# A change to a kernel

A Trainium2 kernel in Tile. Each change is traced through the code before it is run; then its result is given, and at the end why.

## The inputs

From the reference program:

~~~python
D_MODEL = 1024
BATCH = 1
SEQ = 256
DEPTH = 2
N_MEM = 256
N_MIXERS = 2
D_MIX = D_MODEL
ML_HEADS = 4
ML_HEAD_DIM = 192
ML_WIDTH = ML_HEADS * ML_HEAD_DIM
ML_CHUNK = 64
RG_WIDTH = 768
RG_BLOCKS = 8
RG_BLOCK_DIM = RG_WIDTH // RG_BLOCKS
RG_CONV = 4
RG_C = 8.0
XA_HEADS = 4
XA_HEAD_DIM = 64
XA_WIDTH = XA_HEADS * XA_HEAD_DIM
PEER_HEADS = 8
PEER_KEYS = 128
PEER_EXPERTS = PEER_KEYS * PEER_KEYS
PEER_HALF = 128
PEER_QDIM = 2 * PEER_HALF
PEER_TOPK = 16
PEER_TOK_BLOCK = 128
DN_ALPHA = (2 * DEPTH) ** 0.25
DN_BETA = (8 * DEPTH) ** -0.25
LN_EPS = 1e-5
N_A = (DEPTH + 1) // 2
N_B = DEPTH // 2
ML_IN = 4 * ML_WIDTH + 2 * ML_HEADS + XA_WIDTH
RG_IN = 2 * RG_WIDTH + XA_WIDTH
kernel_name = "hybrid_mlstm_rglru_peer_deepnorm"
~~~

The reference program's inputs, by name, type and shape:

~~~text
x: float32 [1, 256, 1024]
mem: float32 [1, 256, 1024]
mlstm_w_in: float32 [1, 1024, 3336]
mlstm_b_gates: float32 [1, 8]
mlstm_norm_g: float32 [1, 768]
rglru_w_in: float32 [1, 1024, 1792]
rglru_conv_w: float32 [1, 4, 768]
rglru_conv_b: float32 [1, 768]
rglru_w_a: float32 [1, 8, 96, 96]
rglru_b_a: float32 [1, 768]
rglru_w_x: float32 [1, 8, 96, 96]
rglru_b_x: float32 [1, 768]
rglru_lam: float32 [1, 768]
xattn_w_kv: float32 [2, 1024, 512]
w_out: float32 [2, 1024, 1024]
ln1_g: float32 [2, 1024]
ln1_b: float32 [2, 1024]
peer_w_q: float32 [2, 1024, 2048]
peer_subkeys: float32 [2, 2, 128, 128]
peer_u: float32 [2, 16384, 1024]
peer_v: float32 [2, 16384, 1024]
ln2_g: float32 [2, 1024]
ln2_b: float32 [2, 1024]
~~~

## The kernel

This version passes the check below. Parts that the changes do not touch are left out, as marked.

~~~python
import math
from contextlib import ExitStack
import concourse.bass as bass
import concourse.tile as tile
from concourse import mybir
F32 = mybir.dt.float32
F32R = mybir.dt.float32r
F16 = mybir.dt.float16
I32 = mybir.dt.int32
U32 = mybir.dt.uint32
AF = mybir.ActivationFunctionType
ALU = mybir.AluOpType
AX = mybir.AxisListType
PSUM = bass.MemoryType.PSUM
DRAM = bass.MemoryType.DRAM
P = 128
D = 1024
T = 256
DT = 8
ALPHA = 4.0 ** 0.25
EPS = 1e-5
GSCALE = 32768.0
N0 = 48
NS = T // 4
NH = P - N0
NEG = -1.0e30
SENT = -3.0e38
RAW_BUFS, HL_BUFS = 5, 3
POOL_COLS = 512
HALF_COLS = 384
NJ = 96
SIDE, MID, OVER = 16, 20, 16
B_BEG, A_END, COLS = SIDE, SIDE + MID + 1, 2 * SIDE + MID + 1
NC = P - NJ + COLS
LEAD = 9
SLOTS = 4
BIG = 4096.0
SKEW = 3
LIST_US, BURST = 1.5, 4
MEM_STEP, MEM_AT = 9, 14
STEP_US = 3.05
LATE = 3
EXTRA = 3
MIX_COLS = 0
GAP = 64
CAND = [(0, 1, 16, 0), (1, 1, 8, 16), (2, 1, 5, 24), (3, 1, 4, 29), (4, 1, 3, 33), (5, 3, 2, 36), (8, 8, 1, 42)]
NCAND = 50
ROWS = [(16, 16), (24, 8), (29, 5), (33, 4), (36, 3), (38, 2), (40, 2), (42, 2)]
TAIL0 = 42
LO, HI, ALL = slice(0, 64), slice(64, 128), slice(0, 128)
def value_order(kept):
    short = list(range(B_BEG)) + list(range(A_END, COLS))
    both = list(range(B_BEG, A_END))
    cols, n, ns = [], COLS, len(short)
    for k in range(n):
        more = (k + 1) * ns // n > k * ns // n
        cols.append((short if more else both).pop(0))
    dense = list(range(NJ, P))
    head, mid, tail = dense[:LEAD], dense[LEAD:-kept], dense[-kept:]
    out = [(c, None) for c in head]
    n, nd = len(mid) + COLS, len(mid)
    for k in range(n):
        if (k + 1) * nd // n > k * nd // n:
            out.append((mid.pop(0), None))
        else:
            out.append((None, cols.pop(0)))
    return out + [(c, None) for c in tail]
def blocks(col):
    return (0, 1) if col is None or B_BEG <= col < A_END else (0,) if col < B_BEG else (1,)
KMAP = [[(0, 0, ALL)], [(0, 1, LO), (1, 1, HI)], [(1, 0, ALL)], [(2, 0, ALL)], [(2, 1, LO), (3, 1, HI)], [(3, 0, ALL)]]
class Trunk:
    def __init__(self, ctx, tc, A, out):
        self.ctx, self.tc, self.nc, self.A, self.out = ctx, tc, tc.nc, A, out
        pool = lambda name, bufs=1, **k: ctx.enter_context(tc.tile_pool(name=name, bufs=bufs, **k))
        self.xp = pool("xp")
        self.const = pool("const")
        self.raw = pool("raw", RAW_BUFS)
# ... lines 78 to 80 left out
        self.rows = pool("rows", 1, space=DRAM).tile([1 + NJ * P, T], F32, name="rows")
        self.slots = []
        self.items = []
        self.order = [value_order(HL_BUFS + (EXTRA if layer else 0)) for layer in range(2)]
        self.vrow = None
        self.flip = False
        self.sides = []
        self.n_load = self.n_split = self.n_got = self.n_flight = 0
        self.kept = {}
        self.loaded, self.split = {}, {}
    def bank(self):
        return self.ps.tile([P, 512], F32, name="bank")
    def copy(self, dst, src, scale=1.0):
        self.flip = not self.flip
        if self.flip:
            self.nc.scalar.activation(dst, src, AF.Copy, scale=scale)
        elif scale == 1.0:
            self.nc.vector.tensor_copy(dst, src)
        else:
            self.nc.vector.tensor_scalar(dst, src, scale, None, op0=ALU.mult)
    def add(self, ap, n, dest=None, keep=None, cuts=1):
        self.items.append((ap, n, dest, keep, [slice(i * n // cuts, (i + 1) * n // cuts) for i in range(cuts)]))
    def pump(self, upto):
        nc = self.nc
        upto = min(upto, len(self.items))
        while self.n_split < upto:
# ... lines 107 to 116 left out
            elif dest is None:
                h = self.hl.tile([P, D], F32R, name="wH")[:, :n]
                l = self.hl.tile([P, D], F32R, name="wL")[:, :n]
# ... lines 120 to 141 left out
            else:
                self.slots.append(home)
            self.load(len(self.items))
    def load(self, upto):
        while self.n_load < upto:
            ap, n, _, _, cuts = self.items[self.n_load]
            home = None
            if type(ap) is int and self.vrow is None:
                break
            if type(ap) is int and self.slots:
                r = home = self.slots.pop(0)
            elif self.n_flight < RAW_BUFS:
                r = self.raw.tile([P, D], F32, name="raw")[:, :n]
                self.n_flight += 1
            else:
                break
            if type(ap) is int:
                self.gather(r, self.A["v"].rearrange("l i p d -> (l i p) d"), self.vrow[:, ap:ap + 1])
            else:
                for c in cuts:
                    self.nc.sync.dma_start(r[:, c], ap[:, c])
            self.loaded[self.n_load] = r, home
            self.n_load += 1
    def gather(self, dst, table, rows):
        self.nc.gpsimd.indirect_dma_start(out=dst, out_offset=None, in_=table,
                                          in_offset=bass.IndirectOffsetOnAxis(ap=rows, axis=0))
    def release(self, *names):
        for n in names:
            del self.kept[n]
            self.n_flight -= 1
        self.load(len(self.items))
    def next(self, ahead=HL_BUFS):
        while callable(self.items[self.n_got][2]) or self.items[self.n_got][3] is not None:
            self.pump(self.n_got + 1)
            self.split.pop(self.n_got, None)
            self.n_got += 1
        i = self.n_got
        self.pump(i + ahead)
        self.n_got += 1
        self.tick()
        return self.split.pop(i)
    def beside(self, gen):
        self.sides.append(gen)
    def tick(self):
        for g in list(self.sides):
            if next(g, self) is self:
                self.sides.remove(g)
    def finish_sides(self):
        while self.sides:
            self.tick()
    pool_cols = MIX_COLS
    chained = False
    cast_dve = False
    def mm3(self, out, sH, sL, mH, mL, start, stop):
        mm = self.nc.tensor.matmul
        mm(out, sH, mH, start=start, stop=False, skip_group_check=True)
        mm(out, sH, mL, start=False, stop=False, skip_group_check=True)
        mm(out, sL, mH, start=False, stop=stop, skip_group_check=True)
    def proj_t(self, ntile, mov):
        mH, mL = mov
        banks = [self.bank() for _ in range((ntile + 1) // 2)]
        for dt in range(DT):
            h, l = self.next()
            for j in range(ntile):
                c = slice(j * P, (j + 1) * P)
                self.mm3(banks[j // 2][:, (j % 2) * T:(j % 2 + 1) * T], h[:, c], l[:, c],
                         mH[:, dt, :], mL[:, dt, :], dt == 0 and j % 2 == 0, dt == DT - 1)
        return banks
    def proj_n(self, splits, stat, order=range(DT), tail=0, hook=(-1, None)):
        sH, sL = stat
        parts = [splits, (512, 256, 256) if tail else splits]
        banks = [[self.bank() for _ in p] for p in parts]
        late = []
        def products(tt, k, late):
            t = slice(tt * P, (tt + 1) * P)
            w = parts[tt][k]
            c0 = sum(parts[tt][:k])
            for n_, dt_, (h, l) in late:
                self.mm3(banks[tt][k][:, :w], sH[:, dt_, t], sL[:, dt_, t], h[:, c0:c0 + w], l[:, c0:c0 + w],
                         n_ == 0, n_ == last[tt])
        last = (DT - 1, DT - 1 - HL_BUFS if tail else DT - 1)
# ... lines 223 to 246 left out
    def split_to(self, dH, dL, src, cast=None):
        (cast or self.nc.scalar.copy)(dH, src)
        self.nc.vector.tensor_sub(dL, src, dH.bitcast(F32))
    def fp32(self, out, lhsT, rhs, start=True, stop=True):
        self.nc.tensor.matmul(out, lhsT, rhs, start=start, stop=stop, skip_group_check=True)
    def idle(self, n):
        b = self.bank()
        for _ in range(n):
            self.nc.tensor.transpose(b[:, :P], self.ident, self.ident)
    def new_x(self):
        xHL = self.xp.tile([P, DT, 2 * T], F32R, name="xHL", tag="x")
        self.xH, self.xL = xHL[:, :, :T], xHL[:, :, T:]
    def constants(self):
        nc, A, c = self.nc, self.A, self.const
        self.new_x()
        self.x = c.tile([P, 2, D], F32, name="x")
        self.cp = c.tile([P, 6, 8], F32, name="cp")
        self.c8 = c.tile([P, 6], F32, name="c8")
        self.n8 = c.tile([P, 6], F32, name="n8")
        tmp = self.tc.tile_pool(name="setup", bufs=1)
        w = tmp.__enter__()
        ji = w.tile([P, P], I32, name="ji")
        nc.gpsimd.iota(ji, pattern=[[1, P]], base=0, channel_multiplier=-1)
        self.ident = c.tile([P, P], F32, name="ident")
        nc.vector.tensor_scalar(self.ident, ji, 0.0, None, op0=ALU.is_equal)
        fi = w.tile([P, P], I32, name="fi")
        nc.gpsimd.iota(fi, pattern=[[1, P]], base=0, channel_multiplier=0)
        self.iota2 = c.tile([P, P, 2], F16, name="iota2")
        nc.vector.tensor_copy(self.iota2, fi.unsqueeze(2).to_broadcast([P, P, 2]))
        self.tiny = c.tile([P, 1], F32, name="tiny")
        nc.vector.memset(self.tiny, 2.0e-35)
        self.eps = c.tile([P, 1], F32, name="eps")
        nc.vector.memset(self.eps, EPS)
        tmp.__exit__(None, None, None)
    def norm(self, y, last, early, fill=False):
# ... lines 282 to 286 left out
        st = self.small.tile([P, 2, 4, 6], F32, name="st", bufs=1)
        mv = self.small.tile([P, 2, 2], F32, name="mv", bufs=1)
        rs = self.small.tile([P, 2], F32, name="rs", bufs=1)
        nm = self.small.tile([P, 1], F32, name="nm", bufs=1)
        Q = 256
        def add(tt, k):
            if fine and tt and k:
                q0, n = 1 + k, 1
            else:
                q0, n = 2 * k, 2
            xs = x[:, tt, q0 * Q:(q0 + n) * Q]
            nc.vector.scalar_tensor_tensor(xs, xs, ALPHA, y[tt][k][:, :n * Q], op0=ALU.mult, op1=ALU.add)
            return tt, q0, n
        def half(tt, q0, n):
            if fine and tt:
                for q in range(q0, q0 + n):
                    nc.vector.bn_stats(st[:, tt, q, :], x[:, tt, q * Q:(q + 1) * Q])
            else:
                nc.vector.bn_stats(st[:, tt, q0 // 2, :], x[:, tt, q0 * Q:(q0 + 2) * Q])
        def stats(tt):
            n = 4 if fine and tt else 2
            nc.vector.bn_aggr(mv[:, tt, :], st[:, tt, :n].rearrange("p a b -> p (a b)"))
            nc.scalar.activation(rs[:, tt:tt + 1], mv[:, tt, 1:2], AF.Sqrt, bias=self.eps)
        def root(tt):
            nc.vector.reciprocal(rs[:, tt:tt + 1], rs[:, tt:tt + 1])
        def center(tt, q, n):
            qs = slice(q * Q, (q + n) * Q)
            xs = x[:, tt, qs]
            nc.vector.scalar_tensor_tensor(xs, xs, mv[:, tt, 0:1], g[:, qs], op0=ALU.subtract, op1=ALU.mult)
        def spread(tt, q, n):
            qs = slice(q * Q, (q + n) * Q)
            xs = x[:, tt, qs]
            nc.vector.scalar_tensor_tensor(xs, xs, rs[:, tt:tt + 1], b[:, qs], op0=ALU.mult, op1=ALU.add)
        def scale(tt, q, n):
            center(tt, q, n), spread(tt, q, n)
        def scale_beside(q, n):
            xs = x[:, 0, q * Q:(q + n) * Q]
            nc.scalar.activation(xs, xs, AF.Identity, bias=nm, scale=rs[:, 0:1])
            for p in range(q, q + n):
                qs = slice(p * Q, (p + 1) * Q)
                nc.gpsimd.tensor_mul(x[:, 0, qs], x[:, 0, qs], g[:, qs])
                nc.gpsimd.tensor_add(x[:, 0, qs], x[:, 0, qs], b[:, qs])
        def store(eng, tt, q, n):
            qs = slice(q * Q, (q + n) * Q)
            eng.dma_start(self.out[tt * P:(tt + 1) * P, qs], x[:, tt, qs])
        def turn(tt, q, n):
            p = self.bank()
            for j in range(2 * n):
                dt = 2 * q + j
                nc.tensor.transpose(p[:, j * P:(j + 1) * P], x[:, tt, dt * P:(dt + 1) * P], self.ident)
            t = slice(tt * P, (tt + 1) * P)
            ds = slice(2 * q, 2 * q + 2 * n)
            self.split_to(self.xH[:, ds, t], self.xL[:, ds, t],
                          p[:, :2 * n * P].rearrange("p (a t) -> p a t", a=2 * n))
# ... lines 341 to 372 left out
        self.pool_cols = D
        self.pump(self.n_got + 2 + (2 if early else 1))
        self.pool_cols = MIX_COLS
# ... lines 376 to 401 left out
        self.release("g", "b")
        def rest():
            yield
            turn(1, 1, 1)
            yield
            turn(0, 2, 2)
            yield
            turn(1, 2, 2)
# ... lines 410 to 429 left out
        def out():
            v4 = vb.rearrange("p (m h d) -> p m h d", m=2, h=4)
            for e in range(2):
                es = slice(e * 64, (e + 1) * 64)
                self.copy(self.kmT[es, e], kb[es, :].rearrange("p (a b) -> p a b", a=2))
                self.copy(self.vm[:, :, e::2, es], v4[:, :, e::2, :])
        return out
    def xattn_scores(self, w, xqT):
        nc = self.nc
        self.pr = [w.tile([P, 4, T], F32, name=f"pr{tt}") for tt in range(2)]
        mx = w.tile([P, 2, 4], F32, name="mx")
        sm = w.tile([P, 2, 4], F32, name="sm")
# ... lines 442 to 467 left out
    def xattn_turn(self, w, copy):
        nc = self.nc
        self.pts = []
        for h in range(4):
            p = self.bank()
            for m in range(2):
                for tt in range(2):
                    nc.tensor.transpose(p[:, m * T + tt * P:m * T + (tt + 1) * P],
                                        self.pr[tt][:, h, m * P:(m + 1) * P], self.ident)
            pT = w.tile([P, 2, T], F32, name="pT", bufs=4)
            copy(pT.rearrange("p a b -> p (a b)"), p)
            self.pts.append(pT)
    def xattn_out(self, hp):
        o = self.bank()
        for e in range(2):
            h = 2 * hp + e
            for m in range(2):
                self.fp32(o[:, :T], self.vm[:, m, h, :], self.pts[h][:, m, :], e == 0 and m == 0, e == 1 and m == 1)
        return self.mixH[:, 6 + hp, :], self.mixL[:, 6 + hp, :], o[:, :T]
    def mem_dest(self, w, m):
        self.kmT = w.tile([P, 2, 2, T], F32, name="kmT")
        self.vm = w.tile([P, 2, 4, P], F32, name="vm")
        self.nc.gpsimd.memset(self.kmT, 0.0)
        self.nc.gpsimd.memset(self.vm, 0.0)
        self.mem = (m.tile([P, DT, T], F32R, name="memH"), m.tile([P, DT, T], F32R, name="memL"))
    def flat2(self, t, k):
        return t[:, 2 * k:2 * k + 2, :].rearrange("p a b -> p (a b)")
    def mlstm_layer(self):
        nc, tc, A = self.nc, self.tc, self.A
        with ExitStack() as ctx:
            w = ctx.enter_context(tc.tile_pool(name="mix0", bufs=1))
            w.tile([P, 104], F32, name="gap0")
            self.mem_dest(w, w)
            w.tile([P, 80], F32, name="gap")
            self.mixH = w.tile([P, DT, T], F32R, name="mixH")
            self.mixL = w.tile([P, DT, T], F32R, name="mixL")
            self.extra = [(w.tile([P, D], F32R, name=f"eH{i}"), w.tile([P, D], F32R, name=f"eL{i}"))
                          for i in range(EXTRA)]
            bg = w.tile([4, 2], F32, name="bg")
            X = (self.xH, self.xL)
            self.pump(3)
            nc.sync.dma_start(bg, A["b_gates"])
            so = w.tile([P, 2, 768], F32, name="so")
            maskn = w.tile([P, P], F32, name="maskn")
# ... lines 512 to 514 left out
            kT = w.tile([P, 4, 2, T], F32, name="kT")
            nc.gpsimd.memset(kT[:, :, 1, :], 0.0)
            rt = w.tile([64, T], F32, name="rt")
            nc.gpsimd.memset(rt, 0.0)
            v1 = w.tile([P, 2, 4, 193], F32, name="v1")
            nc.gpsimd.memset(v1[:, :, :, 192:193], 1.0)
            g2 = w.tile([4, 2, T], F32, name="g2")
            gt = w.tile([4, 6, T], F32, name="gt")
            M = w.tile([4, T], F32, name="M")
            row = ctx.enter_context(tc.tile_pool(name="row", bufs=1, space=DRAM)).tile([4, T], F32, name="row")
            pw = w.tile([P, 4, 384], F32, name="pw")
            s6 = w.tile([P, 4, 6], F32, name="s6")
# ... lines 527 to 580 left out
            def keys(t0, t1):
                for tl in range(t0, t1):
                    src = kg[tl // 2][:, (tl % 2) * T:(tl % 2 + 1) * T]
                    for h, part, rows in KMAP[tl]:
                        nc.scalar.activation(kT[rows, h, part, :], src[rows], AF.Copy, scale=192.0 ** -0.5)
            self.beside(gates())
            qx = self.proj_t(8, X)
            ng = w.tile([P, 768], F32, name="ng")
# ... lines 589 to 591 left out
            qT = w.tile([P, 8, T], F32, name="qT")
# ... lines 593 to 600 left out
            ac = w.tile([P, 2, 4], F32, name="ac")
            em = w.tile([P, 2, 4], F32, name="em")
# ... lines 603 to 607 left out
            for h in range(4):
                parts = [(part, tl) for tl in range(6) for hh, part, _ in KMAP[tl] if hh == h]
                S = self.bank()
# ... lines 611 to 632 left out
            hn = w.tile([P, 2, 768], F32, name="hn")
            def head_norm():
                st = w.tile([P, 2, 4, 6], F32, name="st0")
                mv = w.tile([P, 2, 4, 2], F32, name="mv0")
                dn = w.tile([P, 2, 4], F32, name="dn")
                sc = w.tile([P, 2, 4], F32, name="sc")
                r2 = w.tile([P, 2, 4], F32, name="r2")
# ... lines 640 to 674 left out
            def turn():
                for k in range(3):
                    p = self.bank()
                    for j in range(2):
                        for tt in range(2):
                            dt = 2 * k + j
                            nc.tensor.transpose(p[:, (2 * j + tt) * P:(2 * j + tt + 1) * P],
                                                hn[:, tt, dt * P:(dt + 1) * P], self.ident)
                    self.split_to(self.flat2(self.mixH, k), self.flat2(self.mixL, k), p)
            self.proj_n((512, 512), (self.mixH, self.mixL), (6, 7, 0, 1, 2, 3, 4, 5), HL_BUFS + EXTRA, (2, turn))
    def rglru_layer(self):
        nc, tc, A = self.nc, self.tc, self.A
        with ExitStack() as ctx:
            w = ctx.enter_context(tc.tile_pool(name="mix1", bufs=1))
            w.tile([P, GAP], F32, name="gap")
            self.mixH = w.tile([P, DT, T], F32R, name="mixH")
            self.mixL = w.tile([P, DT, T], F32R, name="mixL")
            self.extra = [(w.tile([P, D], F32R, name=f"eH{i}"), w.tile([P, D], F32R, name=f"eL{i}"))
                          for i in range(EXTRA)]
            cp = self.cp
            wb = w.tile([P, 28, P], F32, name="wb")
            nc.scalar.dma_start(wb, A["rg_blk"])
            X = (self.xH, self.xL)
            c8, n8 = self.c8, self.n8
            gt = w.tile([P, 6, T], F32, name="gt")
            xqT = w.tile([P, 2, T], F32, name="xqT")
            xc = w.tile([P, 6, T], F32, name="xc")
            rr = w.tile([P, 2, 6, T], F32, name="rr")
            xctx = ctx.enter_context(ExitStack())
            xp = xctx.enter_context(tc.tile_pool(name="conv", bufs=1)).tile([P, 6, T + 4], F32, name="xp")
            nc.gpsimd.memset(xp[:, :, 0:4], 0.0)
            junk = w.tile([P, 1], F32, name="junk")
# ... lines 707 to 728 left out
            w2 = ctx.enter_context(tc.tile_pool(name="lru", bufs=1))
            aa = w2.tile([P, 6, T], F32, name="aa")
            th = w2.tile([P, 6, T], F32, name="th")
# ... lines 732 to 744 left out
            def decay(b):
                for i in (2 * b, 2 * b + 1):
                    nc.gpsimd.tensor_mul(rr[:, 1, i, :], xc[:, i, :], rr[:, 1, i, :])
                    nc.scalar.activation(aa[:, i, :], rr[:, 0, i, :], AF.Exp, scale=c8[:, i:i + 1])
                    nc.scalar.activation(th[:, i, :], rr[:, 0, i, :], AF.Tanh, scale=n8[:, i:i + 1])
                    nc.vector.tensor_mul(rr[:, 0, i, :], aa[:, i, :], aa[:, i, :])
                    nc.vector.scalar_tensor_tensor(th[:, i, :], rr[:, 0, i, :], 1.0, th[:, i, :],
                                                   op0=ALU.add, op1=ALU.mult)
            def root(b):
                nc.scalar.activation(fl(th, b), fl(th, b), AF.Sqrt, bias=self.tiny)
            def scan(b):
                nc.vector.tensor_mul(fl(th, b), fl(th, b), fl(rr[:, 1], b))
                for i in (2 * b, 2 * b + 1):
                    nc.vector.tensor_tensor_scan(aa[:, i, :], aa[:, i, :], th[:, i, :], 0.0,
                                                 op0=ALU.mult, op1=ALU.add)
            def mixed(b, cast=None):
                nc.vector.tensor_mul(fl(gt, b), fl(gt, b), fl(aa, b))
                self.split_to(fl(self.mixH, b), fl(self.mixL, b), fl(gt, b), cast)
# ... lines 763 to 812 left out
    def score(self, qT, sk, s, tt, q):
        nc = self.nc
        b = self.bank()
        for j in range(4):
            hp = 4 * q + j
            self.fp32(b[:, j * P:(j + 1) * P], qT[:, hp, tt * P:(tt + 1) * P], sk[:, hp % 2, :], True, True)
        nc.scalar.copy(s[:, 4 * q:4 * q + 4, :].rearrange("p a b -> p (a b)"), b)
    def keys16(self, w, tt, s, heads):
        sv, si, tmp = self.sv[tt], self.si[tt], self.tmp
        for h in heads:
            yield from self.top16(*[(s[:, 2 * h + p, :], sv[:, h, p, :], si[:, h, p, :], tmp[:, p, :])
                                    for p in range(2)])
    def routing(self, w, tt):
        nc = self.nc
        sv, si, tmp = self.sv[tt], self.si[tt], self.tmp
        self.pool_cols = D
        sf = w.tile([P, 8, 2, 16], F16, name="sf")
        nc.vector.tensor_copy(sf, si)
        yield 0.4
        cand = w.tile([P, 8, NCAND], F32, name="cand")
# ... lines 833 to 838 left out
        fv = w.tile([P, 8, 16], F32, name="fv")
        fi = w.tile([P, 8, 16], U32, name="fidx")
# ... lines 841 to 843 left out
        self.pool_cols = 0
        gw = w.tile([P, 8, 16], F32, name="gw")
        gsum = w.tile([P, 8], F32, name="gsum")
        nc.vector.tensor_sub(gw, fv, fv[:, :, 0:1].to_broadcast([P, 8, 16]))
        nc.scalar.activation(gw, gw, AF.Exp)
        ff = w.tile([P, P], F16, name="ff")
        nc.vector.tensor_copy(ff, fi.rearrange("p a b -> p (a b)"))
        yield 0.6
        ge = w.tile([P, 2, 8, P], F16, name="ge")
        ab = w.tile([P, 2, P], F16, name="ab")
        over = w.tile([P, P], F16, name="over")
# ... lines 855 to 864 left out
        ef = w.tile([P, 2, P], F32, name="ef")
        for z in range(2):
            eq = w.tile([P, 8, 16, 16], F16, name="eq")
# ... lines 868 to 879 left out
        ei = w.tile([P, P], I32, name="ei")
# ... lines 881 to 887 left out
        def done():
# ... lines 889 to 897 left out
            gs = w.tile([P, n, 4], F32, name="gs")
# ... lines 899 to 902 left out
    def onehots(self, j):
        nc = self.nc
        oh = self.ohp.tile([P, 3, 2, P, 2], F16, name="oh")
        pairs = lambda a: a.rearrange("p z (q t) -> p (z q) t", t=2).unsqueeze(2).to_broadcast([P, 4, P, 2])
        flat = lambda a: a.rearrange("p z q e t -> p (z q) e t")
        nc.vector.tensor_tensor(flat(oh[:, 1:3]), self.iota2.unsqueeze(1).to_broadcast([P, 4, P, 2]),
                                pairs(self.i12T[:, j]), op=ALU.is_equal)
        two = oh[:, 1].rearrange("p q e t -> p (q e t)").unsqueeze(1).to_broadcast([P, 2, 4 * P])
        nc.vector.tensor_tensor(flat(oh[:, 0:2]), two.rearrange("p z (q e t) -> p z q e t", q=2, t=2), pairs(self.gT[:, j]), op=ALU.mult)
        return oh
    def u_step(self):
        g = self.bank()
        h, l = self.next()
        for dt in range(DT):
            c = slice(dt * P, (dt + 1) * P)
            self.mm3(g[:, :T], h[:, c], l[:, c], self.xH[:, dt, :], self.xL[:, dt, :], dt == 0, dt == DT - 1)
        return g[:, :T]
    def finish(self, lo, hi, j, g, wp):
        nc = self.nc
        t0 = 4 * j
# ... lines 923 to 932 left out
        nc.vector.scalar_tensor_tensor(hi[:, :n, ts], wv[:, N0:N0 + n, :], 1.0 / GSCALE,
                                       hi[:, :n, ts], op0=ALU.mult, op1=ALU.mult)
    def gated(self, hi, j, t0, g):
        nc = self.nc
        gl = g
        nc.scalar.activation(hi[:, j, t0:], gl[:, t0:], AF.Gelu)
        if t0:
            nc.scalar.activation(gl[:, :t0], gl[:, :t0], AF.Gelu)
            nc.vector.tensor_mul(hi[:, j, :t0], hi[:, j, :t0], gl[:, :t0])
    def part_of(self, c, n, tt):
        src = self.lo[:, c:c + n] if c < N0 else self.hi[:, c - N0:c - N0 + n]
        return src[:, :, tt * P:(tt + 1) * P]
    def dump(self, c, n, tt):
        rows = self.rows
        o = rows.offset + (1 + c * P) * T + tt * P
        self.nc.scalar.dma_start(bass.AP(tensor=rows.tensor, offset=o, ap=[[T, P], [P * T, n], [1, P]]),
                                 self.part_of(c, n, tt))
    def used(self, c, tt):
        self.nc.scalar.activation(self.junk, self.part_of(c, 1, tt)[:, 0], AF.Abs,
                                  accum_out=self.marks[:, tt, c:c + 1])
    def lists(self, layer):
        nc = self.nc
        words = self.lo.rearrange("p a b -> p (a b)")
        at = [0]
        def take(*shape, dt=F32):
            n = math.prod(shape)
            w = n if dt is not F16 else (n + 1) // 2
            v = words[:, at[0]:at[0] + w]
            at[0] += w
            assert at[0] <= 16 * T
            v = v if dt is F32 else v.bitcast(dt)
            if len(shape) == 2:
                v = v.rearrange("p (a b) -> p a b", a=shape[0])
            return v
        crow, vrow, go, mA, mB = self.crow, self.vids, self.go, self.marks[:, 0], self.marks[:, 1]
        NR = 2 * SIDE + MID + OVER + 8
        O0 = SIDE + MID
        rest = O0 + OVER
        B0 = rest + 4
        ji, pi, qi = take(P, dt=I32), take(NJ, dt=I32), take(1, dt=I32)
        jv, pc, one1 = take(NJ), take(1), take(1)
        tri, one, pr = take(P, dt=F16), take(P, dt=F16), take(OVER + 2, dt=F16)
        ones = take(OVER)
        aj, kM = take(NJ), take(NJ)
        kA, kB = [take(NJ) for _ in range(2)], [take(NJ) for _ in range(2)]
        R = take(NR)
        ids, id2 = take(NR), take(NR)
        sc, pos, ok, w0 = take(OVER), take(OVER), take(2), take(2)
        slot, W = take(OVER, dt=F16), take(OVER, 2, dt=F16)
        Q = take(OVER, P, dt=F16)
        self.spare = take(512 + T)
        stt, ts, tt_ = nc.vector.scalar_tensor_tensor, nc.vector.tensor_scalar, nc.vector.tensor_tensor
        for tick, g in enumerate((0, 1, 2, 3, 6, 8, 10)):
            nc.vector.tensor_reduce(mB[:, 8 * g:8 * g + 8], self.part_of(8 * g, 8, 1), axis=AX.X, op=ALU.max,
                                    apply_absolute_value=True)
            if tick == 4:
                nc.gpsimd.iota(ji, pattern=[[1, P]], base=0, channel_multiplier=-1)
                nc.gpsimd.iota(pi, pattern=[[1, NJ]], base=1, channel_multiplier=0)
                nc.gpsimd.iota(qi, pattern=[[1, 1]], base=1, channel_multiplier=1)
                nc.gpsimd.memset(one, 1.0)
                nc.gpsimd.memset(ones, 1.0)
            yield 1.25
        ts(tri, ji, 0.0, None, op0=ALU.is_gt)
# ... lines 996 to 999 left out
        yield 1.0
        while not self.marked:
            yield None
        stt(kM, mB, 0.0, aj, op0=ALU.is_gt, op1=ALU.mult)
        stt(kB[0], mB, 0.0, jv, op0=ALU.is_gt, op1=ALU.mult)
        nc.vector.tensor_sub(kA[0], aj, kM)
        nc.vector.tensor_sub(kB[0], kB[0], kM)
        yield 0.9
        def ranks(dst, k, n, last):
            for r in range(n):
                d = dst[:, 8 * r:8 * r + 8]
                nc.vector.max(d, k[r % 2])
                if r + 1 < n or last:
                    nc.vector.match_replace(k[(r + 1) % 2], d, k[r % 2], 0.0)
        ranks(R, kA, SIDE // 8, True)
        yield 1.0
        ranks(R[:, B0:], kB, SIDE // 8, True)
        yield 1.0
        nc.vector.tensor_add(kA[0], kA[0], kM)
        nc.vector.tensor_add(kA[0], kA[0], kB[0])
        yield 0.5
        ranks(R[:, SIDE:], kA, (MID + OVER + 4) // 8, False)
        over = R[:, O0:O0 + OVER + 1]
        ts(pr[:, :OVER + 1], over, 0.0, None, op0=ALU.is_gt)
        yield 2.2
        yield None
        b = self.bank()
        low, tot = b[:, :OVER + 1], b[:, 32:33 + OVER]
        for o, w in ((low, tri), (tot, one)):
            nc.tensor.matmul(o, w, pr[:, :OVER + 1], start=True, stop=True, skip_group_check=True)
# ... lines 1030 to 1032 left out
        ts(ids, R, float(P), pc, op0=ALU.mult, op1=ALU.add)
        yield 0.8
        yield None
        nc.vector.tensor_tensor_scan(sc, ones, tot[:, :OVER], 0.0, op0=ALU.mult, op1=ALU.add)
        ts(ok[:, 0:1], sc[:, OVER - 1:OVER], float(P), None, op0=ALU.is_le)
        stt(ok[:, 0:1], tot[:, OVER:OVER + 1], 0.0, ok[:, 0:1], op0=ALU.is_equal, op1=ALU.mult)
        nc.vector.tensor_copy(go, ok[:, 0:1])
        ts(ids, ids, 0.0, ok[:, 0:1], op0=ALU.max, op1=ALU.mult)
        off = float(layer * P * P - 1)
        spans = ((0, B_BEG, 0, 2.0, 0.0), (B_BEG, A_END, B_BEG, 1.0, 0.0), (A_END, COLS, B0, 2.0, 1.0))
        for c0, c1, r0, k, a in spans:
            ts(crow[:, c0:c1], ids[:, r0:r0 + c1 - c0], k, a, op0=ALU.mult, op1=ALU.add)
            ts(vrow[:, c0:c1], ids[:, r0:r0 + c1 - c0], 1.0, off, op0=ALU.max, op1=ALU.add)
        yield 2.0
        self.ranked = True
        nc.vector.tensor_sub(sc, sc, tot[:, :OVER])
        nc.vector.tensor_add(sc, sc, low[:, :OVER])
        nc.vector.tensor_add(slot, sc, pos)
        for h in range(2):
            r = slice(h * OVER // 2, (h + 1) * OVER // 2)
            full = [P, OVER // 2, P]
            tt_(Q[:, r], self.iota2[:, :, 0].unsqueeze(1).to_broadcast(full),
                slot[:, r].unsqueeze(2).to_broadcast(full), op=ALU.is_equal)
# ... lines 1056 to 1070 left out
    def dense(self, layer, go, words, y):
        nc, tc, rows = self.nc, self.tc, self.rows
        PEng, SPng = mybir.EngineType.PE, mybir.EngineType.SP
        rv = nc.values_load(go[0:1, 0:1], engines=[PEng, SPng], min_val=0, max_val=1)
        with tc.If(rv < 1):
            v, c = words[:, :512], words[:, 512:512 + T]
            for j in range(NJ):
                nc.sync.dma_start(c, rows[1 + j * P:1 + (j + 1) * P, :])
                for k in range(2):
                    nc.sync.dma_start(v, self.A["v"][layer, j][:, 512 * k:512 * (k + 1)])
                    for tt in range(2):
                        self.fp32(y[tt][k], c[:, tt * P:(tt + 1) * P], v, False, False)
    def peer_layer(self, layer):
        nc, tc, A = self.nc, self.tc, self.A
        with ExitStack() as ctx:
            wg = ctx.enter_context(tc.tile_pool(name=f"wglo{layer}", bufs=1))
            self.i12T = wg.tile([P, T // 4, 2, 4], F16, name="i12T")
            self.gT = wg.tile([P, T // 4, 2, 4], F16, name="gT")
            self.marks = wg.tile([P, 2, NJ], F32, name="marks")
            self.junk = wg.tile([P, P], F16, name="junk")
            self.crow = wg.tile([P, COLS], I32, name="crow")
            self.vids = wg.tile([P, COLS], I32, name="vids")
            self.go = wg.tile([P, 1], I32, name="go")
            self.vrow, self.marked, self.ranked = None, False, False
            if layer == 0:
                z = self.gT.rearrange("p a b c -> p (a b c)").bitcast(F32)
                nc.gpsimd.memset(z[0:1, :], 0.0)
                nc.scalar.dma_start(self.rows[0:1, :], z[0:1, :])
            right = ctx.enter_context(ExitStack())
            lo = right.enter_context(tc.tile_pool(name=f"lo{layer}", bufs=1, side="right")).tile([P, N0, T], F32,
# ... lines 1101 to 1103 left out
            with ExitStack() as rctx:
                w = rctx.enter_context(tc.tile_pool(name=f"rt{layer}", bufs=1))
                sk = w.tile([P, 2, P], F32, name="sk")
                nc.scalar.dma_start(sk, A["skT"][layer])
                self.iotac = w.tile([P, 16, 16], F16, name="iotac")
                nc.vector.tensor_copy(self.iotac, self.iota2[:, :16, 0:1].to_broadcast([P, 16, 16]))
                self.edge = w.tile([P, 8, P], F16, name="edge")
                self.wide = w.tile([P, 8, P], F16, name="wide")
# ... lines 1112 to 1114 left out
                self.sv = [w.tile([P, 8, 2, 16], F32, name=f"sv{tt}") for tt in range(2)]
                self.si = [w.tile([P, 8, 2, 16], U32, name=f"sidx{tt}") for tt in range(2)]
                self.tmp = w.tile([P, 4, P], F32, name="tmp")
                qT = w.tile([P, 16, T], F32, name="qT")
                ss = [w.tile([P, 16, P], F32, name=f"s{tt}") for tt in range(2)]
# ... lines 1120 to 1146 left out
                def paced():
                    budget = 0.0
                    for c in route():
                        budget -= c
                        while budget <= 0:
                            yield
                            budget += STEP_US - (0.2 + (D - self.pool_cols) / 960 if self.pool_cols < D else 0)
# ... lines 1154 to 1160 left out
                        def wait():
                            yield
                            yield from paced()
# ... lines 1164 to 1173 left out
            hi_p = ctx.enter_context(tc.tile_pool(name=f"wghi{layer}", bufs=1))
            hi = self.hi = hi_p.tile([P, NH, T], F32, name="wghi")
# ... lines 1176 to 1178 left out
            with ExitStack() as octx:
                self.ohp = octx.enter_context(tc.tile_pool(name=f"oh{layer}", bufs=2))
# ... lines 1181 to 1202 left out
            def tail_lists():
                lists = self.lists(layer)
                marks = [c for g in (4, 5, 7, 9, 11) for c in range(8 * g, 8 * g + 8)]
                budget, n = 0.0, 0
                while True:
                    budget = min(budget + LIST_US, LIST_US)
                    while lists and budget > 0:
                        c = next(lists, -1.0)
                        if c is None:
                            break
                        if c < 0:
                            lists = None
                            break
                        budget -= c
                    for _ in range(4):
                        if marks:
                            self.used(marks.pop(0), 1)
                    self.marked = not marks
                    if 3 * n // 4 > 3 * (n - 1) // 4 and 3 * n // 4 < NJ // 8:
                        self.dump(8 * (3 * n // 4), 8, 1)
                    self.dumped = 3 * n // 4 >= NJ // 8 - 1
                    self.listed = not lists
                    n += 1
                    yield
            side = tail_lists()
            prev = None
            for h in range(NS, NH + 1):
                g = self.u_step() if h < NH else None
                if prev is not None:
                    nc.scalar.activation(prev, prev, AF.Gelu)
                    nc.vector.tensor_mul(hi[:, h - 1, :], hi[:, h - 1, :], prev)
                if h < NH:
                    next(side)
                prev = g
            cp = ctx.enter_context(tc.tile_pool(name=f"cp{layer}", bufs=HL_BUFS))
            cp.tile([P, GAP], F32, name="gap", bufs=1)
            w = self.xp.tile([P, DT * 2 * T], F32, name="slots", tag="x")
# ... lines 1240 to 1244 left out
            def coef(i):
                c, col = order[i]
                src = hi[:, place[col] if c is None else c - N0, :]
                tts = blocks(col)
                pool, z = (ends, i - NC + kept) if layer and i >= NC - kept else (cp, "")
                cH = pool.tile([P, T], F32R, name=f"cH{z}")
                cL = pool.tile([P, T], F32R, name=f"cL{z}")
                ts = slice(tts[0] * P, (tts[-1] + 1) * P)
                self.split_to(cH[:, ts], cL[:, ts], src[:, ts])
                return cH, cL
            halves = self.rows.rearrange("r (h t) -> (r h) t", h=2)
            def coef_rows():
                c = cols.pop(0)
                h = blocks(c)
                self.gather(hi[:, place[c], h[0] * P:(h[-1] + 1) * P], self.rows if len(h) > 1 else halves,
                            self.crow[:, c:c + 1])
            cs = [coef(0), coef(1)]
            y = self.y = [[self.bank() for _ in range(2)] for _ in range(2)]
            late, closed = [], False
            def products(tt, c0, n, part):
                t = slice(tt * P, (tt + 1) * P)
                k, o = divmod(c0, 512)
                for i_, (h, l), (cH, cL) in part:
                    self.mm3(y[tt][k][:, o:o + n], cH[:, t], cL[:, t], h[:, c0:c0 + n], l[:, c0:c0 + n],
                             i_ == 0, i_ == NC - 1)
            for i in range(NC):
                if i + 2 > NC - 1:
                    self.pool_cols = 512
                late.append((i, self.next(min(HL_BUFS, NC - i)), cs.pop(0)))
                if not closed:
                    next(side)
                if self.vrow is not None and cols:
                    coef_rows()
                if self.vrow is None and self.ranked and self.dumped:
                    self.vrow = self.vids
                    self.pool_cols, self.chained = 0, False
                    for _ in range(BURST):
                        coef_rows()
                if not closed and self.vrow is not None and self.listed and i > 0:
                    closed = True
                    self.dense(layer, self.go, self.spare, y)
                    right.close()
                    if layer == 0:
                        kv = self.later.enter_context(tc.tile_pool(name="kv1", bufs=1, side="right"))
                        m = right.enter_context(tc.tile_pool(name="mem1", bufs=1, side="right"))
                        self.mem_dest(kv, m)
                        m.tile([P, 80], F32, name="gap")
                        self.kvw = [(m.tile([P, D], F32R, name=f"kH{c}"), m.tile([P, D], F32R, name=f"kL{c}"))
                                    for c in range(3)]
                    else:
                        ends = right.enter_context(tc.tile_pool(name="ends", bufs=1, side="right"))
                        self.extra = [(ends.tile([P, D], F32R, name=f"eH{e}"),
                                       ends.tile([P, D], F32R, name=f"eL{e}")) for e in range(EXTRA)]
                if i + 2 < NC:
                    cs.append(coef(i + 2))
                if i + 1 > NC - kept:
                    continue
                for tt in blocks(order[i][1]):
                    for k in range(2):
                        products(tt, 512 * k, 512, late)
                late = []
            assert closed and not cols
            self.pool_cols = MIX_COLS
            if layer:
                products(0, 0, 512, late), products(0, 512, 512, late)
                ln = self.norm([y[0], [y[1][0], y[1][1][:, :256], y[1][1][:, 256:]]], True, False)
                next(ln), products(1, 0, 512, late)
                next(ln), products(1, 512, 256, late)
# ... lines 1313 to 1325 left out
    def plan(self):
        A = self.A
        def w(name, n, dts=range(DT)):
            for dt in dts:
                self.add(A[name][dt], n)
        def part(name, dst, k, pool=True):
            fl = lambda t: t[:, 2 * k:2 * k + 2, :].rearrange("p a b -> p (a b)")
            to = lambda: (fl(dst()[0]), fl(dst()[1]))
            to.pool = pool
            self.add(A[name][k], 512, to)
        def first(name):
            w(name, 1024, range(3))
            for k in range(4):
                part("memT", lambda: self.mem, k)
                w(name, 1024, (3 + k,))
            w(name, 1024, (7,))
        def norm(n, layer):
            for k in "gb":
                ap = A[f"{n}_{k}"][layer]
                self.add(bass.AP(tensor=ap.tensor, offset=ap.offset, ap=[[0, P], [1, D]]), D, None, k)
        def tail(layer):
# ... lines 1347 to 1354 left out
            for i, (c, col) in enumerate(self.order[layer]):
                e = i - NC + HL_BUFS + EXTRA
                self.add(A["v"][layer, c] if col is None else col, D, e if layer and 0 <= e < EXTRA else None)
                k, r = divmod(i - MEM_AT, MEM_STEP)
                if layer == 0 and r == 0 and 0 <= k < 7:
                    if k < 4:
                        part("memT", lambda: self.mem, k, False)
                    else:
                        self.add(A["wkv"][1, k - 4], D, lambda c=k - 4: self.kvw[c])
# ... lines 1364 to 1379 left out
    def build(self):
        nc = self.nc
        with self.tc.manual_schedule():
            self.constants()
            self.plan()
            self.mlstm_layer()
            with ExitStack() as self.later:
                self.peer_layer(0)
                self.rglru_layer()
            self.peer_layer(1)
def tile_trunk(tc, A, out):
    with ExitStack() as ctx:
        Trunk(ctx, tc, A, out).build()
def layout(inp):
# ... lines 1394 to 1397 left out
    rows = lambda w: w.reshape(DT, P, w.shape[-1])
# ... lines 1399 to 1403 left out
    W = 768
# ... lines 1405 to 1414 left out
    col = lambda t: t.reshape(6, P).T
# ... lines 1416 to 1435 left out
    i2, slot = np.meshgrid(np.arange(P), np.arange(P), indexing="ij")
# ... lines 1437 to 1443 left out
def kernel(**inputs):
# ... lines 1445 to 1451 left out
    for name, a in layout(inputs).items():
        a = _np.ascontiguousarray(a)
        arrays[f"in_{name}_dram"] = a
        args[name] = nc.dram_tensor(f"in_{name}_dram", a.shape, _mybir.dt.from_np(a.dtype), kind="ExternalInput").ap()
    out = nc.dram_tensor("out_0_dram", (T, D), F32, kind="ExternalOutput").ap()
# ... lines 1457 to 1461 left out
~~~

## The check

Each version is built for the chip and then run in the instruction-level simulator with its race detector on. The run must end, and the outputs must be finite and agree with the reference within bounds. A version can fail by a data race, a semaphore race, a deadlock, NaN or inf, wrong values, a read of memory that it has not written, or a refusal by the build. The simulator fills memory that was never written with NaN and refuses most reads of bytes that still belong to an earlier tile. Tile gives a tile its slot at its first write; tiles of one tag take their slots in the order in which the code first writes them, while other ready work may be reordered; a deadlock over slots is found when the kernel is built.

## Change 1, to the kernel above

~~~diff
--- before.py
+++ after.py
@@ -28,15 +28,15 @@
 RAW_BUFS, HL_BUFS = 5, 3
 POOL_COLS = 512
 HALF_COLS = 384
-NJ = 96
-SIDE, MID, OVER = 16, 20, 16
+NJ = 104
+SIDE, MID, OVER = 20, 16, 16
 B_BEG, A_END, COLS = SIDE, SIDE + MID + 1, 2 * SIDE + MID + 1
 NC = P - NJ + COLS
 LEAD = 9
 SLOTS = 4
 BIG = 4096.0
 SKEW = 3
-LIST_US, BURST = 1.5, 4
+LIST_US, LOOK = 1.8, 14
 MEM_STEP, MEM_AT = 9, 14
 STEP_US = 3.05
 LATE = 3
@@ -82,7 +82,7 @@
         self.slots = []
         self.items = []
         self.order = [value_order(HL_BUFS + (EXTRA if layer else 0)) for layer in range(2)]
-        self.vrow = None
+        self.vrow, self.early, self.begun, self.values = None, {}, set(), set()
         self.flip = False
         self.sides = []
         self.n_load = self.n_split = self.n_got = self.n_flight = 0
@@ -148,14 +148,20 @@
             home = None
             if type(ap) is int and self.vrow is None:
                 break
-            if type(ap) is int and self.slots:
+            if self.n_load in self.early:
+                r = home = self.early.pop(self.n_load)
+            elif type(ap) is int and self.slots:
                 r = home = self.slots.pop(0)
             elif self.n_flight < RAW_BUFS:
                 r = self.raw.tile([P, D], F32, name="raw")[:, :n]
                 self.n_flight += 1
+            elif self.slots and self.n_load in self.values:
+                r = home = self.slots.pop(0)
             else:
                 break
-            if type(ap) is int:
+            if home is not None and self.n_load in self.begun:
+                pass
+            elif type(ap) is int:
                 self.gather(r, self.A["v"].rearrange("l i p d -> (l i p) d"), self.vrow[:, ap:ap + 1])
             else:
                 for c in cuts:
@@ -165,6 +171,15 @@
     def gather(self, dst, table, rows):
         self.nc.gpsimd.indirect_dma_start(out=dst, out_offset=None, in_=table,
                                           in_offset=bass.IndirectOffsetOnAxis(ap=rows, axis=0))
+    def begin(self):
+        for k in range(self.n_load, len(self.items)):
+            if not self.slots:
+                break
+            ap = self.items[k][0]
+            if type(ap) is int:
+                r = self.early[k] = self.slots.pop(0)
+                self.begun.add(k)
+                self.gather(r, self.A["v"].rearrange("l i p d -> (l i p) d"), self.vrow[:, ap:ap + 1])
     def release(self, *names):
         for n in names:
             del self.kept[n]
@@ -965,10 +980,13 @@
                 v = v.rearrange("p (a b) -> p a b", a=shape[0])
             return v
         crow, vrow, go, mA, mB = self.crow, self.vids, self.go, self.marks[:, 0], self.marks[:, 1]
-        NR = 2 * SIDE + MID + OVER + 8
-        O0 = SIDE + MID
+        S8 = -(-SIDE // 8)
+        M0 = 8 * S8
+        O0 = M0 + MID
         rest = O0 + OVER
-        B0 = rest + 4
+        B0 = rest + 8
+        NR = B0 + 8 * S8
+        assert MID % 8 == OVER % 8 == 0
         ji, pi, qi = take(P, dt=I32), take(NJ, dt=I32), take(1, dt=I32)
         jv, pc, one1 = take(NJ), take(1), take(1)
         tri, one, pr = take(P, dt=F16), take(P, dt=F16), take(OVER + 2, dt=F16)
@@ -982,7 +1000,7 @@
         Q = take(OVER, P, dt=F16)
         self.spare = take(512 + T)
         stt, ts, tt_ = nc.vector.scalar_tensor_tensor, nc.vector.tensor_scalar, nc.vector.tensor_tensor
-        for tick, g in enumerate((0, 1, 2, 3, 6, 8, 10)):
+        for tick, g in enumerate((0, 1, 2, 3, 6, 8, 10, 12)):
             nc.vector.tensor_reduce(mB[:, 8 * g:8 * g + 8], self.part_of(8 * g, 8, 1), axis=AX.X, op=ALU.max,
                                     apply_absolute_value=True)
             if tick == 4:
@@ -1005,20 +1023,26 @@
         nc.vector.tensor_sub(kA[0], aj, kM)
         nc.vector.tensor_sub(kB[0], kB[0], kM)
         yield 0.9
-        def ranks(dst, k, n, last):
+        part8 = take(2, 8)
+        def ranks(dst, k, n, some=None):
             for r in range(n):
                 d = dst[:, 8 * r:8 * r + 8]
                 nc.vector.max(d, k[r % 2])
-                if r + 1 < n or last:
+                if r + 1 == n and some is not None:
+                    nc.vector.tensor_copy(some[:, :SIDE % 8], d[:, :SIDE % 8])
+                    d = some
+                if r + 1 < n or some is not None:
                     nc.vector.match_replace(k[(r + 1) % 2], d, k[r % 2], 0.0)
-        ranks(R, kA, SIDE // 8, True)
-        yield 1.0
-        ranks(R[:, B0:], kB, SIDE // 8, True)
-        yield 1.0
-        nc.vector.tensor_add(kA[0], kA[0], kM)
-        nc.vector.tensor_add(kA[0], kA[0], kB[0])
+            return k[n % 2]
+        nc.gpsimd.memset(part8, -1.0)
+        leftA = ranks(R, kA, S8, part8[:, 0])
+        yield 1.5
+        leftB = ranks(R[:, B0:], kB, S8, part8[:, 1])
+        yield 1.5
+        nc.vector.tensor_add(kM, leftA, kM)
+        nc.vector.tensor_add(kA[0], leftB, kM)
         yield 0.5
-        ranks(R[:, SIDE:], kA, (MID + OVER + 4) // 8, False)
+        ranks(R[:, M0:], kA, (MID + OVER) // 8 + 1)
         over = R[:, O0:O0 + OVER + 1]
         ts(pr[:, :OVER + 1], over, 0.0, None, op0=ALU.is_gt)
         yield 2.2
@@ -1039,12 +1063,12 @@
         nc.vector.tensor_copy(go, ok[:, 0:1])
         ts(ids, ids, 0.0, ok[:, 0:1], op0=ALU.max, op1=ALU.mult)
         off = float(layer * P * P - 1)
-        spans = ((0, B_BEG, 0, 2.0, 0.0), (B_BEG, A_END, B_BEG, 1.0, 0.0), (A_END, COLS, B0, 2.0, 1.0))
+        spans = ((0, B_BEG, 0, 2.0, 0.0), (B_BEG, A_END, M0, 1.0, 0.0), (A_END, COLS, B0, 2.0, 1.0))
         for c0, c1, r0, k, a in spans:
             ts(crow[:, c0:c1], ids[:, r0:r0 + c1 - c0], k, a, op0=ALU.mult, op1=ALU.add)
             ts(vrow[:, c0:c1], ids[:, r0:r0 + c1 - c0], 1.0, off, op0=ALU.max, op1=ALU.add)
         yield 2.0
-        self.ranked = True
+        self.vrow = self.vids
         nc.vector.tensor_sub(sc, sc, tot[:, :OVER])
         nc.vector.tensor_add(sc, sc, low[:, :OVER])
         nc.vector.tensor_add(slot, sc, pos)
@@ -1091,7 +1115,7 @@
             self.crow = wg.tile([P, COLS], I32, name="crow")
             self.vids = wg.tile([P, COLS], I32, name="vids")
             self.go = wg.tile([P, 1], I32, name="go")
-            self.vrow, self.marked, self.ranked = None, False, False
+            self.vrow, self.marked = None, False
             if layer == 0:
                 z = self.gT.rearrange("p a b c -> p (a b c)").bitcast(F32)
                 nc.gpsimd.memset(z[0:1, :], 0.0)
@@ -1218,11 +1242,13 @@
                         if marks:
                             self.used(marks.pop(0), 1)
                     self.marked = not marks
-                    if 3 * n // 4 > 3 * (n - 1) // 4 and 3 * n // 4 < NJ // 8:
-                        self.dump(8 * (3 * n // 4), 8, 1)
-                    self.dumped = 3 * n // 4 >= NJ // 8 - 1
+                    if 4 * n // 5 > 4 * (n - 1) // 5 and 4 * n // 5 < NJ // 8:
+                        self.dump(8 * (4 * n // 5), 8, 1)
+                    self.dumped = 4 * n // 5 >= NJ // 8 - 1
                     self.listed = not lists
                     n += 1
+                    if n >= NH - NS - 2:
+                        self.pool_cols, self.chained = 0, False
                     yield
             side = tail_lists()
             prev = None
@@ -1253,11 +1279,17 @@
                 self.split_to(cH[:, ts], cL[:, ts], src[:, ts])
                 return cH, cL
             halves = self.rows.rearrange("r (h t) -> (r h) t", h=2)
-            def coef_rows():
-                c = cols.pop(0)
-                h = blocks(c)
-                self.gather(hi[:, place[c], h[0] * P:(h[-1] + 1) * P], self.rows if len(h) > 1 else halves,
-                            self.crow[:, c:c + 1])
+            sent = [i for i, (_, col) in enumerate(order) if col is not None]
+            def coef_rows(i):
+                n = 0
+                while cols and sent[COLS - len(cols)] <= i + LOOK and n < 4:
+                    c = cols.pop(0)
+                    h = blocks(c)
+                    self.gather(hi[:, place[c], h[0] * P:(h[-1] + 1) * P], self.rows if len(h) > 1 else halves,
+                                self.crow[:, c:c + 1])
+                    n += 1
+            if self.vrow is not None:
+                self.begin()
             cs = [coef(0), coef(1)]
             y = self.y = [[self.bank() for _ in range(2)] for _ in range(2)]
             late, closed = [], False
@@ -1273,13 +1305,8 @@
                 late.append((i, self.next(min(HL_BUFS, NC - i)), cs.pop(0)))
                 if not closed:
                     next(side)
-                if self.vrow is not None and cols:
-                    coef_rows()
-                if self.vrow is None and self.ranked and self.dumped:
-                    self.vrow = self.vids
-                    self.pool_cols, self.chained = 0, False
-                    for _ in range(BURST):
-                        coef_rows()
+                if self.vrow is not None and self.dumped:
+                    coef_rows(i)
                 if not closed and self.vrow is not None and self.listed and i > 0:
                     closed = True
                     self.dense(layer, self.go, self.spare, y)
@@ -1354,6 +1381,7 @@
                 self.add(A["u"][layer, i], D)
             for i, (c, col) in enumerate(self.order[layer]):
                 e = i - NC + HL_BUFS + EXTRA
+                self.values.add(len(self.items))
                 self.add(A["v"][layer, c] if col is None else col, D, e if layer and 0 <= e < EXTRA else None)
                 k, r = divmod(i - MEM_AT, MEM_STEP)
                 if layer == 0 and r == 0 and 0 <= k < 7:
~~~

### Trace

1. The diff in order.
 - Constants: NJ 96→104, SIDE 16→20, MID 20→16, LIST_US 1.5→1.8. BURST goes, LOOK=14 comes.
 - `__init__`: new `early`, `begun`, `values`.
 - `load`: takes an early slot first, and gives a free slot to a value item when `raw` is full.
 - `begin`: gathers value rows into slots in advance.
 - `lists`: new R layout, an eighth reduce group, `part8`, new `ranks`, `spans`, and `vrow` set directly.
 - `peer_layer`: `ranked` goes.
 - `tail_lists`: dump pace 4/5, `pool_cols=0` from n=14.
 - Value loop: `coef_rows(i)` with LOOK, and `begin()` before it.
 - `plan`: records value item numbers.

2. Derived numbers. B_BEG=20, A_END=37, COLS=57, NC=24+57=81. `value_order` has 40 one-block and 17 two-block columns. Dense is 104..127: head 9, mid 12 (layer 0) or 9 (layer 1), tail 3 or 6. The first and last entries are dense, so `i_ == 0` and `i_ == NC - 1` still open and close both token blocks.

3. Are all 104 marks of block 1 written? The reduces cover groups 0,1,2,3,6,8,10,12. `used` covers 4,5,7,9,11, which is 40 columns at 4 per tick (n=0..9). Together that is 13 groups, or 104 columns. Group 12 reads hi[48:56], finished since NS=64 steps are past. The block 0 marks are in lines left out.

4. Dumps. `4*n//5` rises at n=0,2,3,4,5,7,8,9,10,12,13,14,15, giving indices 0..12. The last is dump(96,8,1), and `rows` has 1+104*128 rows. Sixteen side calls (h=64..79) give n=0..15, so all dumps are issued before the value loop and `dumped` becomes true at n=15.

5. Do the list buffers overwrite undumped parts of `lo`? The iotas run at tick 4. The budget goes 1.8, .55, -.7 (n=0); 1.1, -.15 (n=1); 1.65, .4, -.85 (n=2), so they land at n=2, just before dump(8). They and the memsets touch words 0..233 and 403..492, which are columns 0 and 1. Those were dumped at n=0 and reduced at tick 0. Words beyond 2048 belong to Q, spare and part8, written well after n=2. No undumped column is hit.

6. Space in words: 233, 339, 476, 492, then aj and kM 700, kA and kB 1116, R 1204, ids and id2 1380, small ones 1416, slot and W 1440, Q 2464, spare 3232, part8 3248. The assert allows 4096. Before padding, marks, crow and vids grow by 96 bytes a partition.

7. R layout: S8=3, M0=24, O0=40, rest=56, B0=64, NR=88. Writes are A 0..24, B 64..88, middle 24..64 (5 rounds). Every column is written once and none overlap. The `over` slice 40..56 lies in the middle span.

8. `ranks` by hand, n=3. r=0 goes k0→k1, r=1 goes k1→k0. r=2 takes the max of k0, copies 4 of 8 values into `some`, and match_replace removes those 4 into k1. The remaining four are -1, which no key equals (keys are ≥0). The return is k[1], correct for n=3. Ranks 21..24 stay in the keys and reappear in the middle, while `spans` reads only 20 of A and of B. Then kM becomes leftA+kM, and kA[0] becomes leftB+kM; the sets are disjoint. The part8 memset (GpSimd) and the copy (Vector) touch the same bytes, and Tile orders them with a semaphore.

9. `spans`: crow 20..37 takes ids 24..41, so crow column 36 starts from ids column 40=O0. Formerly O0 equalled A_END-1; now it does not. Whether the hidden overflow lines write column `A_END-1` or `O0` cannot be seen.

10. When is `vrow` set? n=5 passes `tri`; n=6..9 wait for marks. n=10: .9 and ranks A (-.6). n=11: ranks B (-.3). n=12: adds and middle (-1.2). n=13: None. n=14: matmuls, ids, None. n=15: spans, yield 2.0. `self.vrow = self.vids` comes after that yield, so at n=16, i=0 of the value loop. By the printed yields `begin()` is not reached before the loop, and `early` stays empty. If a hidden line moved this earlier, `early`/`begun` make `load` take the same slot without a second gather, which is consistent.

11. Are coefficient columns gathered before use? sent[0]=9. At i=0 columns with sent 9,10,11,12 go (limit 14, four a step); at i=1, in layer 0, 13 and 15. `coef(9)` is called at i=7, later. Density is below one column a step, so the lead holds. The `while cols` guard protects `sent[...]`, and `assert not cols` holds, as i+14≥80 from i=66.

12. Destinations `hi[:, place[c]]`: 56 slots are free and 57 columns are needed, so one reuses an earlier column's slot; before, 48 and 53, so five did. The first column is read by `coef(9)` at i=7, and column 57 is sent near i=60. `place` is hidden but the pressure falls. Reads of `rows` after dumps are tracked by Tile, and a GpSimd gather waits on a completion semaphore.

13. Dense items in slots. `w` has tag "x" with one buffer, so its first write waits for the last reader of `xHL`, the u steps, all traced earlier. A Sync DMA waiting there holds only later value loads, and the PE needs none of them for the u steps, so no cycle forms. `pump` gives the slot back by `self.slots.append(home)`.

14. Are layer 0's slots still in `self.slots` in layer 1? Formerly `vrow is None` kept them unused until the next `w`. Now `elif self.slots and self.n_load in self.values` has no such gate. In layer 1, from about h=72, `n_load` reaches value items with five raws in flight. If the list still held views of layer 0's `w`, a DMA would write bytes owned by the current `xHL`. Whether the lines after the value loop (1313 to 1325) clear the list is not printed; no printed line clears it or proves it uncleared.

15. PSUM: the lists' bank is taken at n=14, then g and four `y` banks; nothing else rotates except the later overflow bank. Closing needs `listed`, reached no later than before, ahead of the memT part after order 14 that needs `self.mem`.

16. Weighing: the rank arithmetic, layout, dumps and look-ahead all close. The riskiest new access is a dense value load into a slot. Inside one layer the tag "x" release closes it; across layers it rests on an unseen reset. The second doubt is O0 against A_END-1 in the overflow lines. No printed line produces a failure, so the forecast is a narrow pass. If it failed, a write through a stale slot would be met first.

Verdict before the run: it passes the check (chance of passing: 57 in 100).

### Result

The version deadlocked.

~~~text
DeadlockException: Deadlock detected!
Tile xHL_10715 (needed by I-10883, InstTensorCopy from kernel.py::263) is waiting for a slot of tag 'x' of pool 'xp' (bufs=1); all of that tag's slots are held by slots_8151.
Tile raw_10970 (needed by I-10971, InstDMACopy from kernel.py::168) is waiting for a slot of tag 'raw' (without tag= or offset=, a tile's tag is its name) of pool 'raw' (bufs=5); all of that tag's slots are held by raw_10766, raw_10788, raw_10790, raw_10796, raw_10802.
If the tiles on a line above must be live at the same time, raise bufs= for their tag or give some of them another tag.
  line 1485, in kernel: with _tile.TileContext(nc) as tc:
~~~

## Trying a fix

Step 14 found it: very likely a layer 1 value load takes a stale view of slots_8151. That later use keeps the tag 'x' slot from xHL_10715; raw_10970 then waits behind the stalled layer. The list must be emptied once layer 0's last value item is split.

~~~diff
--- before.py
+++ after.py
@@ -1332,4 +1332,5 @@
                 late = []
             assert closed and not cols
+            self.slots = []
             self.pool_cols = MIX_COLS
             if layer:
~~~

By the end of the value loop, `next` has split every value item of the layer and all homes are back, so emptying the list loses no pending load. Until the next layer makes its `slots` tile, value items can only take `raw`, and slots_8151 ends with layer 0. The setup at the next `slots` tile is not printed but must supply fresh views. The main risks are the unseen overflow lines and the never yet simulated ranks and gathers. Chance of passing: 82 in 100.

The patched version passed the check.

The build now finishes and the check passes, which bears out the stale list; the patched version was not run on a chip. The patch cures the fault for the check and keeps the new branch, giving up only layer 1's draws on layer 0's views. "The list must be emptied once layer 0's last value item is split" is too narrow: the start of `peer_layer` would serve too. "All homes are back" and the fresh views rest partly on left-out lines, a guess that the pass supports.

## Why change 1 failed

The rule is that a tile of a `bufs=1` tag gives up its slot only after every access to it, however late that access stands in the code. It follows from Tile's releases, which depend on all accessors, and the message shows its effect. Before the change only `type(ap) is int` items drew from `self.slots`, and the `self.vrow is None` break stopped them until the new layer's `slots` tile existed, so a full leftover list did no harm.

On a chip. The build stops while the instructions are being ordered, so no program exists and nothing reaches a chip.

The trace in hindsight. Step 14 found the right branch and list, then went wrong about the outcome. It expected that "a DMA would write bytes owned by the current `xHL`". Tile counts the stale view as an access to the old tile, so the old tile keeps its slot and the build meets a cycle instead. Step 16 let a possible unseen reset carry the forecast of a narrow pass, and expected a write through a stale slot as the first failure; both were wrong. The printed lines lean the other way: `self.slots.append(home)` refills the list, and no printed line after `assert closed and not cols` empties it.

Step 13's "so no cycle forms" covers only the wait it looked at, the `slots` tile waiting for the old `xHL`. The opposite wait, the next `xHL` on the old `slots` tile, was never tried. The doubt about `O0` in step 9 is untouched by the repair, and the patched version passed.

To carry over. When a change lets more kinds of load draw from a list of tile views, check that no load that the code issues after the first write of the next tile of that tag can still draw an old view, because one such access keeps a bufs=1 slot held and can deadlock the build.
